# A change to a kernel

A Trainium2 kernel in Tile for eight cores. Each change is traced through the code before it is run; then its result is given, and at the end why.

## The inputs

From the reference program:

~~~python
D_MODEL = 1024
BATCH = 1
SEQ = 256
DEPTH = 2
HEAD_DIM = 64
N_ATTN_HEADS = D_MODEL // HEAD_DIM
N_DIFF_HEADS = N_ATTN_HEADS // 4
DIL_GROUPS = ((128, 1), (512, 4), (2048, 16))
HEADS_PER_DIL = (N_ATTN_HEADS - N_DIFF_HEADS) // len(DIL_GROUPS)
N_DIL_HEADS = HEADS_PER_DIL * len(DIL_GROUPS)
DIL_WIDTH = N_DIL_HEADS * HEAD_DIM
DIFF_QK_DIM = HEAD_DIM // 2
DIFF_QK_WIDTH = N_DIFF_HEADS * 2 * DIFF_QK_DIM
DIFF_V_WIDTH = N_DIFF_HEADS * HEAD_DIM
ATTN_IN_WIDTH = 3 * DIL_WIDTH + 2 * DIFF_QK_WIDTH + DIFF_V_WIDTH
ATTN_SPLITS = [DIL_WIDTH, 2 * DIL_WIDTH, 3 * DIL_WIDTH,
               3 * DIL_WIDTH + DIFF_QK_WIDTH, 3 * DIL_WIDTH + 2 * DIFF_QK_WIDTH]
BLOCK = 128
HGRN_HEADS = 8
HGRN_EXPAND = 128
HGRN_FORGET_DIM = HGRN_HEADS * HGRN_EXPAND
HGRN_VDIM = D_MODEL // HGRN_HEADS
HGRN_CHUNK = 64
HGRN_IN_WIDTH = 2 * HGRN_FORGET_DIM + 2 * D_MODEL
D_FF = 2816
N_EXPERTS = 8
TOP_K = 2
D_FF_EXPERT = 3584
N_EVEN = (DEPTH + 1) // 2
N_ODD = DEPTH // 2
def setup_float32(seed: int = 0) -> dict:
    key = jax.random.key(0)
    ks = iter(jax.random.split(key, 40))
    nrm = lambda shape, scale: jax.random.normal(next(ks), shape, F32) * scale
    gain = lambda shape: 1.0 + nrm(shape, 0.02)
    D, E, O = D_MODEL, N_EVEN, N_ODD
    return {
        "x": nrm((BATCH, SEQ, D), 1.0),
        "attn_norm": gain((E, D)),
        "attn_w_in": nrm((E, D, ATTN_IN_WIDTH), D ** -0.5),
        "dil_q_gain": gain((E, HEAD_DIM)),
        "dil_k_gain": gain((E, HEAD_DIM)),
        "diff_q_gain": gain((E, DIFF_QK_DIM)),
        "diff_k_gain": gain((E, DIFF_QK_DIM)),
        "diff_lambda_q1": nrm((E, DIFF_QK_DIM), 0.1),
        "diff_lambda_k1": nrm((E, DIFF_QK_DIM), 0.1),
        "diff_lambda_q2": nrm((E, DIFF_QK_DIM), 0.1),
        "diff_lambda_k2": nrm((E, DIFF_QK_DIM), 0.1),
        "diff_out_gain": gain((E, HEAD_DIM)),
        "attn_w_out": nrm((E, D, D), D ** -0.5),
        "ffn_norm": gain((E, D)),
        "ffn_w_gate": nrm((E, D, D_FF), D ** -0.5),
        "ffn_w_up": nrm((E, D, D_FF), D ** -0.5),
        "ffn_w_down": nrm((E, D_FF, D), D_FF ** -0.5),
        "hgrn_norm": gain((O, D)),
        "hgrn_w_in": nrm((O, D, HGRN_IN_WIDTH), D ** -0.5),
        "hgrn_lb_logits": nrm((DEPTH, HGRN_FORGET_DIM), 0.5),
        "hgrn_out_gain": gain((O, HGRN_VDIM)),
        "hgrn_w_out": nrm((O, D, D), D ** -0.5),
        "moe_norm": gain((O, D)),
        "moe_w_router": nrm((O, D, N_EXPERTS), D ** -0.5),
        "moe_w_gate": nrm((O, N_EXPERTS, D, D_FF_EXPERT), D ** -0.5),
        "moe_w_up": nrm((O, N_EXPERTS, D, D_FF_EXPERT), D ** -0.5),
        "moe_w_down": nrm((O, N_EXPERTS, D_FF_EXPERT, D), D_FF_EXPERT ** -0.5),
    }
def setup_float32(seed=0):
    import zlib
    import numpy as np
    out = dict(_drawn_inputs(seed))
    spreads = {}
    factors = {'dil_q_gain': 3.86,
     'dil_k_gain': 2.762,
     'diff_q_gain': 3.966,
     'diff_k_gain': 3.127,
     'diff_lambda_q1': 2.787,
     'diff_lambda_k1': 8.0,
     'diff_out_gain': 2.781,
     'hgrn_out_gain': 2.766,
     'ffn_norm': 3.067,
     'moe_norm': 3.418}
    for name, (base, spread) in spreads.items():
        noise = np.random.default_rng([zlib.crc32(name.encode()), seed]).standard_normal(out[name].shape)
        drawn = base * np.exp(spread * noise) if base else spread * noise
        out[name] = __import__('jax').numpy.asarray(drawn.astype(out[name].dtype))
    for name, factor in factors.items():
        out[name] = (out[name] * factor).astype(out[name].dtype)
    return out
def setup_inputs():
    return {k: jnp.asarray(v).astype(jnp.bfloat16) for k, v in setup_float32(0).items()}
~~~

## The kernel

This version passes the check below. Parts that the changes do not touch are left out, as marked.

~~~python
import contextlib
import math
import numpy as np
import ml_dtypes
import concourse.bass as bass
from concourse import mybir
from concourse.kernels.custom_comms.mesh import tile_mesh_allgather_device, tile_mesh_alltoall_device
F32 = mybir.dt.float32
F16 = mybir.dt.float16
BF = mybir.dt.bfloat16
I32 = mybir.dt.int32
U16 = mybir.dt.uint16
AF = mybir.ActivationFunctionType
ALU = mybir.AluOpType
AX = mybir.AxisListType
ALL = ("core_a", "core_b", "hbm")
RG = [list(range(8))]
EPS = 1e-6
LAM_INIT = 0.8 - 0.6 * math.exp(-0.3 * 0)
def input_shard_spec():
    return {
        "attn_w_out": (None, None, ALL),
# ... lines 23 to 35 left out
BIG = 1e30
# ... lines 37 to 57 left out
    def __init__(self, base, size):
        self.o, self.end = base, base + size
    def __call__(self, nbytes):
        o = self.o
        self.o += (nbytes + 31) // 32 * 32
        assert self.o <= self.end, (self.o, self.end)
        return o
SZ = {F32: 4, F16: 2, BF: 2, I32: 4}
def kernel(tc, ins, outs):
# ... lines 67 to 73 left out
    TOTAL = P_SZ + X_SZ + E1_SZ + E2_SZ + GU_SZ
    bP = Bump(0, P_SZ)
# ... lines 76 to 79 left out
    with tc.sbuf_pool(name="sb", bufs=1) as pool, nc.allow_low_precision("fp16 activations"), nc.allow_non_contiguous_dma("weights"), contextlib.ExitStack() as es, tc.manual_schedule(engines={mybir.EngineType.PE, mybir.EngineType.Activation, mybir.EngineType.DVE, mybir.EngineType.SP}):
        def T(b, name, shape, dt):
            n = SZ[dt]
            for s in shape[1:]:
                n *= s
            return pool.tile(shape, dt, name=name, offset=b(n))
# ... lines 86 to 105 left out
        ssA = [T(bP, f"ssA{i}", [128, 8, 2], F32) for i in range(2)]
# ... lines 107 to 109 left out
        sst = T(bP, "sst", [128, 2], F32)
# ... lines 111 to 155 left out
        def colload(t, c, ap, p0, n):
            g.dma_start(out=t[p0:p0 + n, c:c + 1], in_=ap.rearrange("o d -> d o"))
# ... lines 158 to 179 left out
        def wload(out_, in_, probe, units=4):
            todo.append((out_, in_, probe, units))
        def pump(upto=None, hold=None):
            while todo and (upto is None or issued[0] < upto):
                out_, in_, probe, units = todo.pop(0)
                nc.sync.dma_start(out=out_, in_=in_)
                probes.append((probe, units))
                issued[0] += 1
                while sum(u for _, u in probes) >= 16:
                    nc.sync.value_load(probes.pop(0)[0])
            if hold is not None:
                nc.sync.value_load(hold.bitcast(I32))
# ... lines 192 to 197 left out
        def kload(t, src, n):
            for h in range(4):
                wload(t[:, 2 * h:2 * h + 2, :], src.rearrange("(k p) f -> p k f", p=128)[:, 2 * h:2 * h + 2, :], t[0:1, 2 * h + 1, n - 2:n].bitcast(I32), 3 if n < 512 else 4)
# ... lines 201 to 213 left out
        def load_gu(b):
            pair = []
            for j, src in enumerate((mg, mu)):
                t = pool.tile([128, 8, 512], BF, name=f"wgu{b}_{j}", offset=GU0 + (2 * b + j) * 8192)
                kload(t, src[:, b * 512:(b + 1) * 512], 512)
                pair.append(t)
            wgu.append(pair)
        wdn = []
        def load_dn(n):
            for i in range(len(wdn), len(wdn) + n):
                off = E20 + i * 2048 if i < 12 else E10 + (i - 12) * 2048 if i < 24 else GU0 + (i - 24) * 2048
                t = pool.tile([128, 4, 256], BF, name=f"wdn{i}", offset=off)
                f0, c0 = i % 7 * 512, i // 7 * 256
                wload(t[:], md[f0:f0 + 512, c0:c0 + 256].rearrange("(k p) d -> p k d", p=128), t[0:1, 3, 254:256].bitcast(I32))
                wdn.append(t)
# ... lines 229 to 237 left out
        epsc = T(bP, "epsc", [128, 1], F32)
        v.memset(epsc[:], EPS)
        psW = es.enter_context(tc.psum_pool(name="psW", bufs=1, reuse_waits="tile"))
        wps = psW.tile([128, 256], F32, name="wps")
        def warm(n):
            for _ in range(n):
                nc.tensor.matmul(wps[:], lhsT=wz[:, 0:128], rhs=wz[:], start=True, stop=True)
        def table(func):
            s.activation(tdum[0:1, 1:2], tdum[0:1, 0:1], func)
# ... lines 247 to 250 left out
        with tc.psum_pool(name="psA", bufs=1, reuse_waits="tile") as ps:
# ... lines 252 to 266 left out
            for i in range(2):
                pt = ps.tile([128, 8, 128], BF, name=f"ptx{i}", tag=f"b{i}")
# ... lines 269 to 287 left out
            pq = ps.tile([128, 256], F32, name="pq", tag="b2")
            pk = [ps.tile([128, n], F32, name=f"pk{i}", tag=("b3", "b0", "b1")[i]) for i, n in enumerate((256, 128, 128))]
            pv = [ps.tile([128, 256], F32, name=f"pv{t}", tag=("b4", "b2")[t]) for t in range(2)]
            def proj(o, t, s0, s1, c0, first, last):
                for z, hx in enumerate((hi, lo)):
                    for k in range(8):
                        nc.tensor.matmul(o[:, c0:c0 + (s1 - s0) * 64], lhsT=hx[:, k, t * 128:(t + 1) * 128], rhs=wqkv[:, k, s0:s1, :], start=first and k + z == 0, stop=last and k + z == 8)
                        if s0 == 0 and z == 0:
                            warm(1)
# ... lines 297 to 327 left out
            def gains():
                v.tensor_copy(gqb[0:64, 1:2], gqb[0:64, 0:1])
                v.tensor_copy(gkb[0:64, 1:2], gkb[0:64, 0:1])
                v.tensor_scalar(gcol[:], gqb[:], 0.125, None, ALU.mult)
                v.tensor_copy(gk32[:], gkb[:])
                v.tensor_scalar(gcol[64:128, 1:2], gqb[64:128, 1:2], 32.0 ** -0.5, None, ALU.mult)
                v.tensor_tensor(gcol[:], gcol[:], gk32[:], ALU.mult)
            def mkbias(i):
                v.tensor_scalar(bias[:, i, :], dist[:], par[:, i:i + 1], None, ALU.mult)
            norm(1, pk[0][:], 0, 5, lambda: v.tensor_scalar(dist[:, 128:256], dist[:, 128:256], par[:, 12:13], None, ALU.add))
            qT = T(bA, "qT", [128, 2, 128], F32)
            kT = T(bA, "kT", [128, 2, 256], F32)
            pqT = ps.tile([128, 2, 128], F32, name="pqT", tag="b5")
# ... lines 341 to 348 left out
            for f in (1, 0):
                s.activation(qT[:, f, :], pqT[:, f, :], AF.Copy, scale=gcol[:, f:f + 1])
            table(AF.Exp)
            vlist = [(t, z, k) for t in range(2) for z in range(2) for k in range(8)]
            def vproj(n):
                for t, z, k in vlist[:n]:
                    nc.tensor.matmul(pv[t][:], lhsT=(hi, lo)[z][:, k, t * 128:(t + 1) * 128], rhs=wqkv[:, k, 8:12, :], start=k + z == 0, stop=k + z == 8)
                del vlist[:n]
# ... lines 357 to 359 left out
            pkT = ps.tile([128, 2, 256], F32, name="pkT", tag="b6")
            def vscale(t):
                v.tensor_scalar(vs[:, t, :], pv[t][:], rsx[:, t:t + 1], None, ALU.mult)
# ... lines 363 to 369 left out
            sA = ps.tile([128, 512], F32, name="sA", tag="b0")
            sB = ps.tile([128, 256], F32, name="sB", tag="b3")
            sD = [ps.tile([128, 256], F32, name=f"sD{i}", tag=("b5", "b1")[i]) for i in range(2)]
# ... lines 373 to 379 left out
            for i in range(2):
                v.tensor_tensor_reduce(lamj[:], lamb[:, 2 * i, :], lamb[:, 2 * i + 1, :], 1.0, 0.0, ALU.mult, ALU.add, lam[:, i:i + 1])
            s.activation(lam[:], lam[:], AF.Exp)
            nlam = T(bA, "nlam", [128, 1], F32)
            g.tensor_tensor(nlam[:], lam[:, 1:2], lam[:, 0:1], ALU.subtract)
            g.tensor_scalar(nlam[:], nlam[:], -LAM_INIT, None, ALU.add)
            g.tensor_scalar(docol[64:128, :], dob[64:128, :], 1.0 - LAM_INIT, None, ALU.mult)
            nc.tensor.matmul(sD[0][:], lhsT=qT[64:96, 1, :], rhs=kT[64:96, 1, :], start=True, stop=True)
# ... lines 388 to 395 left out
            Z = T(bA, "Z", [128, 3], F32)
            for i in range(2):
                o = 768 + 256 * i
                v.tensor_tensor_reduce(sc[:, o:o + 256], sD[i][:], bias[:, 3, :], 1.0, -3e38, ALU.add, ALU.max, mx[:, 1 + i:2 + i])
                v.tensor_scalar(mx[:, 1 + i:2 + i], mx[:, 1 + i:2 + i], -1.0, None, ALU.mult)
                s.activation(Pm[:, o:o + 256], sc[:, o:o + 256], AF.Exp, bias=mx[:, 1 + i:2 + i], accum_out=Z[:, 1 + i:2 + i])
            v.tensor_tensor_reduce(sc[:, 512:768], sB[:], bias[:, 2, :], 1.0, -3e38, ALU.add, ALU.max, mx[:, 3:4])
            v.tensor_tensor_reduce(sc[:, 0:512], sA[:], bias[:, 0:2, :].rearrange("p a b -> p (a b)"), 1.0, -3e38, ALU.add, ALU.max, mx[:, 0:1])
            v.tensor_scalar(mx[:, 0:1], mx[:, 0:1], mx[:, 3:4], -1.0, ALU.max, ALU.mult)
            s.activation(vs[:, 0, :], pv[0][:], AF.Copy, scale=rsx[:, 0:1])
            s.activation(Pm[:, 0:768], sc[:, 0:768], AF.Exp, bias=mx[:, 0:1], accum_out=Z[:, 0:1])
            table(AF.Sqrt)
            v.reciprocal(Z[:, 1:3], Z[:, 1:3])
            v.tensor_tensor(Z[:, 2:3], Z[:, 2:3], nlam[:], ALU.mult)
            Pd = T(bA, "Pd", [128, 256], F16)
            v.tensor_scalar(Pd[:], Pm[:, 768:1024], Z[:, 1:2], None, ALU.mult)
            v.scalar_tensor_tensor(Pd[:], Pm[:, 1024:1280], Z[:, 2:3], Pd[:], ALU.mult, ALU.add)
            dg = T(bA, "dg", [128, 128], F16)
            v.reciprocal(Z[:, 0:1], Z[:, 0:1])
            v.tensor_scalar(dg[:], id16[:], Z[:, 0:1], None, ALU.mult)
            vscale(1)
            pp4 = [ps.tile([128, 2, 128], F32, name=f"ppt{b}", tag=("b5", "b1", "b6", "b0")[b]) for b in range(4)]
            PT = T(Bump(hi_off, 4096), "PT", [128, 8, 128], F16)
            pm = [ps.tile([128, 128], F32, name=f"pm{f}", tag=("b3", "b4")[f]) for f in range(2)]
            pm2 = [None]
            pd = ps.tile([128, 128], F32, name="pd", tag="b2")
# ... lines 422 to 424 left out
            def pvm(b):
                f, g2 = b // 2, b % 2
                if b == 2:
                    pm2[0] = ps.tile([128, 128], F32, name="pm2", tag="b0")
                for t in range(2):
                    nc.tensor.matmul((pm2[0] if b == 2 else pm[f])[g2 * 64:(g2 + 1) * 64, :], lhsT=vs[:, t, b * 64:(b + 1) * 64], rhs=PT[:, 2 * b + t, :], start=t == 0, stop=t == 1)
            def ptm(b):
                for t in range(2):
                    o = (0, 512, 256)[b] + t * 128
                    nc.tensor.matmul(pp4[b][:, t, :], lhsT=Pm[:, o:o + 128], rhs=dg[:], start=True, stop=True)
# ... lines 435 to 437 left out
            ptm(0)
            s.activation(PT[:, 0:2, :], pp4[0][:], AF.Copy)
            ptm(1)
            pvm(3)
            s.activation(sqd[64:128, :], pm[1][64:128, :], AF.Square, scale=0.125)
            v.tensor_copy(PT[:, 2:4, :], pp4[1][:])
            nc.tensor.matmul(pd[64:128, :], lhsT=one16[64:128, :], rhs=sqd[64:128, :], start=True, stop=True)
            s.activation(rd[64:128, :], pd[64:128, :], AF.Sqrt, bias=epsc[64:128, :])
            ptm(2)
            s.activation(PT[:, 4:6, :], pp4[2][:], AF.Copy)
            pvm(0)
            pvm(1)
            v.reciprocal(rd[64:128, :], rd[64:128, :])
            v.scalar_tensor_tensor(mixs[64:128, 1, :], pm[1][64:128, :], docol[64:128, :], rd[64:128, :], ALU.mult, ALU.mult)
            pvm(2)
            s.activation(mixs[:, 0, :], pm[0][:], AF.Copy)
            s.activation(mixs[0:64, 1, :], pm2[0][0:64, :], AF.Copy)
            v.tensor_copy(col[:], colb[:])
            v.tensor_copy(idw[:, 128:136], wrb[:])
        pump(23, mixs[0:1, 1, 0:2])
        tile_mesh_allgather_device(tc, hallA[:], mixs[:].rearrange("p f t -> p (f t)"), "R p f -> S p R f", replica_groups=RG, stream="a")
        def send_h(ph_, gc, h, hall, ss_in, upto):
# ... lines 460 to 462 left out
            pr = psS.tile([128, 2], F32, name="pssr", tag="prs")
            for t in range(2):
                nc.tensor.matmul(pr[:, t:t + 1], lhsT=hsq[:, t * 128:(t + 1) * 128], rhs=onesb[:, 0:1], start=True, stop=True)
            s.activation(sst[:], pr[:], AF.Copy)
            pump(upto, sst[0:1, 0:1])
            with tc.collective(replica_groups=RG, shared_outs=[hall[:], ss_in[:]], sems=2, stream="b") as cc:
                i1 = cc.remote_dma_broadcast_einops(hall[:], hgs[:], remote_sem=cc.sems[1], repeat="R p f -> S p R f")
                i0 = cc.remote_dma_broadcast_einops(ss_in[:], sst[:], remote_sem=cc.sems[0], repeat="R p f -> S p R f")
                cc.wait_inc(cc.sems[0], i0, acquire=[ss_in[:]])
                cc.wait_inc(cc.sems[1], i1, acquire=[hall[:]])
        def rstd_token(ss_in):
            v.tensor_reduce(rtok[:], ss_in[:].rearrange("p r t -> p t r"), AX.X, ALU.add)
            s.activation(rtok[:], rtok[:], AF.Sqrt, bias=epsc[:], scale=1.0 / 1024)
            v.reciprocal(rtok[:], rtok[:])
        def bcast_mm(ps_tile, col_, scr):
            v.tensor_copy(scr[:], col_[:].unsqueeze(2).to_broadcast([128, 2, 128]))
            for t in range(2):
                nc.tensor.matmul(ps_tile[:, t * 128:(t + 1) * 128], lhsT=scr[:, t, :], rhs=id32, start=True, stop=True)
        hsq_off = bP.o
        hsq = T(bP, "hsq", [128, 256], BF)
        g2row = T(Bump(hsq_off, 512), "g2row", [128, 128], F32)
        hg32 = hown[0]
        h3t = T(bP, "h3t", [128, 2, 128], F16)
        idp = T(bP, "idp", [128, 2, 128], F16)
        rstd = T(bP, "rstd", [128, 256], F32)
        rtok = T(bP, "rtok", [128, 2], F32)
        rex = T(bP, "rex", [128, 2, 128], F32)
        mm = T(bP, "mm", [128, 96], F32)
        cnti = T(bP, "cnti", [1, 2], I32)
        cntf = T(bP, "cntf", [1, 2], F32)
        sst_ = contextlib.ExitStack()
        psS = sst_.enter_context(tc.psum_pool(name="psS", bufs=1, reuse_waits="tile"))
        if True:
            with tc.psum_pool(name="psO", bufs=1, reuse_waits="tile") as ps:
                po = ps.tile([128, 256], F32, name="po")
# ... lines 498 to 500 left out
                for n in range(8):
                    h, f = n // 2, n % 2
                    nc.tensor.matmul(po[:], lhsT=wo[:, h, f, :], rhs=mixv[:, 2 * h:2 * h + 2, f, :], start=False, stop=n == 7)
                send_h(po, col[:, 0:1], hown[0], hallB, ssA[0], 26)
            for b in range(4, 7):
                load_gu(b)
            with tc.psum_pool(name="psF", bufs=1, reuse_waits="tile") as ps:
                FT = [(0, 128), (128, 128), (256, 96)]
# ... lines 509 to 512 left out
                warm(12)
                rstd_token(ssA[0])
                table(AF.Silu)
                prs = psS.tile([128, 256], F32, name="prs", tag="prs")
                pgt = []
                for i, (f0, fn) in enumerate(FT):
                    pg = [ps.tile([128, 256], F32, name=f"pg{i}{j}", tag=f"g{2 * (i % 2) + j}") for j in range(2)]
                    for j, w in enumerate((wfg, wfu)):
                        for k in range(8):
                            nc.tensor.matmul(pg[j][0:fn, :], lhsT=w[:, k, f0:f0 + fn], rhs=hallB[:, k, :], start=k == 0, stop=k == 7)
                        if i == 0 and j == 0:
                            bcast_mm(prs, rtok, rex)
                            s.activation(rstd[:], prs[:], AF.Copy)
                    t = gu[i % 2]
                    v.tensor_tensor(t[0][0:fn, :], pg[0][0:fn, :], rstd[0:fn, :], ALU.mult)
                    s.activation(sil[i % 2][0:fn, :], t[0][0:fn, :], AF.Silu)
                    v.tensor_tensor(t[1][0:fn, :], pg[1][0:fn, :], rstd[0:fn, :], ALU.mult)
                    v.tensor_tensor(hid[0:fn, i, :], sil[i % 2][0:fn, :], t[1][0:fn, :], ALU.mult)
                snd = T(bE2, "snd", [128, 8, 256], F16)
                pd2 = [ps.tile([128, 2, 256], F32, name=f"pd2{i}", tag=f"g{i}") for i in (2, 3, 0, 1)]
                def fdown(b, i0, i1):
                    for i in range(i0, i1):
                        for j in range(2):
                            f0, fn = FT[i]
                            d = 2 * b + j
                            nc.tensor.matmul(pd2[b][:, j, :], lhsT=wfd[0:fn, i, d * 128:(d + 1) * 128], rhs=hid[0:fn, i, :], start=i == 0 and j == 0, stop=i == 2 and j == 1)
# ... lines 539 to 542 left out
                fdown(1, 2, 3)
                s.activation(snd[:, 2:4, :], pd2[1][:], AF.Copy)
                fdown(2, 0, 3)
                v.tensor_copy(snd[:, 4:6, :], pd2[2][:])
                fdown(3, 0, 3)
                s.activation(snd[:, 6:8, :], pd2[3][:], AF.Copy)
                table(AF.Sqrt)
                pump(41, snd[0:1, 7, 0:2])
                tile_mesh_alltoall_device(tc, hallA[:], snd[:], replica_groups=RG, stream="a")
                load_dn(12)
                pr2 = ps.tile([128, 256], F32, name="pr2", tag="g0")
                nc.tensor.matmul(pr2[:], lhsT=id32, rhs=hown[0][:], start=True, stop=False)
                warm(14)
                for r in range(8):
                    nc.tensor.matmul(pr2[:], lhsT=id16[:], rhs=hallA[:, r, :], start=False, stop=r == 7)
                send_h(pr2, col[:, 1:2], hown[1], hallB, ssA[1], 44)
            with tc.psum_pool(name="psH", bufs=1, reuse_waits="tile") as ps:
                bH = Bump(E10, E1_SZ)
# ... lines 561 to 569 left out
                pg2 = ps.tile([128, 128], F32, name="pg2", tag="t3")
                warm(3)
                nc.tensor.matmul(pg2[:], lhsT=ones32[:], rhs=rex[:, 0, :], start=True, stop=True)
                v.tensor_copy(g2row[:], pg2[:])
                warm(3)
                rstd_token(ssA[1])
                table(AF.Sigmoid)
                s.activation(lb, lbv[:, 0:1], AF.Sigmoid)
                prs = psS.tile([128, 256], F32, name="prs2", tag="prs")
                pp = {a: ps.tile([128, 256], F32, name=f"pp{a}", tag=f"pp{a}") for a in (1, 0, 3)}
# ... lines 580 to 582 left out
                def proj(a):
                    for k in range(8):
                        nc.tensor.matmul(pp[a][:], lhsT=whi[:, k, a, :], rhs=hallB[:, k, :], start=k == 0, stop=k == 7)
                proj(1)
                bcast_mm(prs, rtok, rex)
                v.tensor_copy(raw[1][:], pp[1][:])
                v.tensor_scalar(olb, lb, -1.0, 1.0, ALU.mult, ALU.add)
                v.tensor_scalar(nolb, lb, -1.0, None, ALU.add)
                v.tensor_tensor(nrm[1][:], raw[1][:], prs[:], ALU.mult)
                v.tensor_copy(rstd[:], prs[:])
                proj(0)
                pvh = ps.tile([128, 2, 128], F32, name="pvh", tag="t1")
# ... lines 595 to 602 left out
                G = T(bH, "G", [128, 4, 2, 32], F32)
                R = T(bH, "R", [128, 4, 2, 32], F32)
                s.activation(sig[1][:], nrm[1][:], AF.Sigmoid)
                s1 = sig[1][:].rearrange("p (a b) -> p a b", a=8)
                s.activation(d1[:, :, 0:1], s1[:, :, 0:1], AF.Identity, scale=olb, bias=lb)
                v.tensor_scalar(d0[:].rearrange("p a b -> p (a b)"), sig[1][:], olb, lb, ALU.mult, ALU.add)
                v.memset(d0[:, :, 0:1], 0.0)
                s.activation(raw[0][:], pp[0][:], AF.Copy)
                g.tensor_tensor(nrm[0][:], raw[0][:], rstd[:], ALU.mult)
                s.activation(kk[:], sig[1][:], AF.Identity, scale=nolb, bias=olb)
                s.activation(sig[0][:], nrm[0][:], AF.Sigmoid)
                v.tensor_tensor_scan(G[:].rearrange("p a b c -> p (a b c)"), d0[:].rearrange("p a b -> p (a b)"), d1[:].rearrange("p a b -> p (a b)"), 0.0, ALU.mult, ALU.add)
                for t in range(2):
                    s.activation(vh[:, t, :], pvh[:, t, :], AF.Copy, scale=rtok[:, t:t + 1])
                g.tensor_tensor(qs[:], nrm[0][:], sig[0][:], ALU.mult)
                k4 = kk[:].rearrange("p (a b c) -> p a b c", a=4, b=2)
                q4 = qs[:].rearrange("p (a b c) -> p a b c", a=4, b=2)
                def bc(t, b):
                    return t[:, :, b, 31:32].to_broadcast([128, 4, 32])
                KT = T(bH, "KT", [128, 4, 2, 32], F32)
                QT = T(bH, "QT", [128, 4, 2, 32], F32)
                QE = T(bH, "QE", [128, 4, 2, 32], F16)
                QV = T(bH, "QV", [128, 3, 64], F16)
                KS = T(bH, "KS", [128, 4, 2, 32], F16)
# ... lines 627 to 631 left out
                v.tensor_tensor(dec2[:, :, 0], G[:, :, 0, 31], G[:, :, 1, 31], ALU.mult)
                v.reciprocal(R[:], G[:])
                v.tensor_tensor(dd[:], dec2[:, 1, 0:1], dec2[:, 2, 0:1], ALU.mult)
                g.tensor_tensor(QT[:], q4, G[:], ALU.mult)
# ... lines 636 to 644 left out
                psc2 = ps.tile([128, 2, 64], F32, name="psc2", tag="t2")
                pks = ps.tile([128, 2, 128], F16, name="pks", tag="t3")
# ... lines 647 to 650 left out
                kst = T(bH, "kst", [128, 2, 128], F16)
                s.activation(kst[:], pks[:], AF.Copy)
                s.activation(sig[3][:], nrm[3][:], AF.Sigmoid)
                table(AF.Sqrt)
                v.copy_predicated(PTm[:], cmask.rearrange("p (a b) -> p a b", a=2).bitcast(U16), psc2[:])
                S16 = T(bH, "S16", [128, 3, 128], F16)
                pka = ps.tile([128, 2, 128], F32, name="pka", tag="t1")
                pkb = ps.tile([128, 128], F32, name="pkb", tag="pp1")
# ... lines 659 to 664 left out
                po2 = [ps.tile([128, 2, 64], F32, name=f"po{i}", tag=("pp0", "t2")[i]) for i in range(2)]
# ... lines 666 to 675 left out
                pso = ps.tile([128, 2], F32, name="pso", tag="t1")
# ... lines 677 to 679 left out
                ro = T(bH, "ro", [128, 2], F32)
                s.activation(ro[:], pso[:], AF.Sqrt, bias=epsc[:], scale=1.0 / 128)
                sg = T(bH, "sg", [128, 256], F32)
                sg4, sig4 = (x_[:].rearrange("p (a b c) -> p a b c", a=2, b=2) for x_ in (sg, sig[3]))
                v.reciprocal(ro[:], ro[:])
                prb = ps.tile([128, 256], F32, name="prb", tag="pp1")
                bcast_mm(prb, ro, rex)
# ... lines 687 to 689 left out
                v.tensor_tensor(os_[:], sg[:], prb[:], ALU.mult)
                pump(62, os_[0:1, 0:2])
                tile_mesh_allgather_device(tc, hallA[:], os_[:], "R p f -> S p R f", replica_groups=RG, stream="a")
                load_dn(12)
                ph = ps.tile([128, 256], F32, name="ph", tag="t1")
                phT = [ps.tile([128, 128], F32, name=f"phT{t}", tag=("t2", "t3")[t]) for t in range(2)]
                pl = ps.tile([128, 2, 8], F32, name="pl", tag="pp0")
                hgT = hgs[:].rearrange("p (t d) -> p t d", t=2)
                plw = T(bP, "plw", [128, 2, 8], F32)
                for t in range(2):
                    nc.tensor.matmul(phT[t][:], lhsT=hown[1][:, t * 128:(t + 1) * 128], rhs=id32, start=True, stop=False)
                nc.tensor.matmul(ph[:], lhsT=id32, rhs=hown[1][:], start=True, stop=False)
                def h2T(t):
                    for r in range(8):
                        nc.tensor.matmul(phT[t][:], lhsT=hallA[:, r, t * 128:(t + 1) * 128], rhs=who[:, r, :], start=False, stop=r == 7)
                warm(10)
                for r in range(8):
                    nc.tensor.matmul(ph[:], lhsT=who[:, r, :], rhs=hallA[:, r, :], start=False, stop=r == 7)
                v.tensor_scalar(hg32[:], ph[:], col[:, 2:3], None, ALU.mult)
                h2T(0)
                for t in range(2):
                    nc.tensor.matmul(pl[:, t, :], lhsT=hg32[:, t * 128:(t + 1) * 128], rhs=idw[:, 128:136], start=True, stop=True)
                h2T(1)
                v.tensor_tensor(hgT[:, 0, :], phT[0][:], g2row[:], ALU.mult)
                s.activation(rex[:, 0, :], phT[0][:], AF.Square, accum_out=sst[:, 0:1])
                v.tensor_copy(plw[:], pl[:])
                v.tensor_tensor(hgT[:, 1, :], phT[1][:], g2row[:], ALU.mult)
                s.activation(rex[:, 1, :], phT[1][:], AF.Square, accum_out=sst[:, 1:2])
                for t in range(2):
                    s.activation(h3t[:, t, :], phT[t][:], AF.Copy)
            bM = Bump(X0, X_SZ)
            hidm = T(bM, "hidm", [128, 28, 256], BF)
            xe = [T(bM, f"xe{k}", [128, 2, 256], BF) for k in range(4)]
            sel_off = bM.o
            sel = T(bM, "sel", [128, 2, 256], BF)
            selg = T(bM, "selg", [128, 2, 256], BF)
            sg2 = T(bM, "sg2", [128, 2, 256], BF)
            hallT = hallB[:].rearrange("p (t r) d2 -> p t r d2", t=2).rearrange("p t r (q d) -> p t (r q) d", q=2)
            hb = hallT.bitcast(BF)
            sst_.close()
            ps = sst_.enter_context(tc.psum_pool(name="psM", bufs=1, reuse_waits="tile"))
            pgs = [ps.tile([128, 2, 256], F32, name=f"pgm{i}") for i in range(4)]
            if True:
                pump(67, sst[0:1, 0:1])
                with tc.collective(replica_groups=RG, shared_outs=[hallT, L9[:], ssA[0][:]], sems=3, stream="b") as cc:
                    i0 = cc.remote_dma_broadcast_einops(L9[:], plw[:].rearrange("p t e -> p (t e)"), remote_sem=cc.sems[0], repeat="R p f -> S p R f")
                    i1 = cc.remote_dma_broadcast_einops(hallT, hgT, remote_sem=cc.sems[1], repeat="R p t d -> S p t R d")
                    i2 = cc.remote_dma_broadcast_einops(ssA[0][:], sst[:], remote_sem=cc.sems[2], repeat="R p f -> S p R f")
                    cc.wait_inc(cc.sems[0], i0, acquire=[L9[:]])
                    cc.wait_inc(cc.sems[2], i2, acquire=[ssA[0][:]])
                    cc.wait_inc(cc.sems[1], i1, acquire=[hallT])
                pump()
                pxr = [ps.tile([128, 2, 256], F32, name=f"pxr{i}", tag=f"r{i}") for i in range(2)]
                for p_ in pgs + pxr:
                    for j in range(2):
                        nc.tensor.matmul(p_[:, j, :], lhsT=wz[:, 0:128], rhs=wz[:], start=True, stop=True)
                lg = mm[:, 0:16].rearrange("p (t e) -> p t e", t=2)
                v.tensor_reduce(mm[:, 0:16], L9[:].rearrange("p r f -> p f r"), AX.X, ALU.add)
                L = mm[:, 20:36].rearrange("p (a b) -> p a b", a=2)
                M8 = mm[:, 36:52].rearrange("p (a b) -> p a b", a=2)
                t16 = mm[:, 52:68].rearrange("p (a b) -> p a b", a=2)
                own, gate, rt, rtr = mm[:, 68:70], mm[:, 70:72], mm[:, 72:74], mm[:, 74:76]
                pos = mm[:, 76:79]
                v.tensor_tensor(t16, lg, par[:, 4:12].unsqueeze(1).to_broadcast([128, 2, 8]), ALU.mult)
                v.tensor_reduce(own, t16, AX.X, ALU.add)
                for t in range(2):
                    v.max(M8[:, t, :], lg[:, t, 0:8])
                v.tensor_tensor(rt, own, M8[:, :, 1], ALU.is_ge)
                rtb = T(bP, "rtb", [128, 2], BF)
                v.tensor_copy(rtb[:], rt)
                ppos = ps.tile([128, 4], F32, name="ppos", tag="tr")
                nc.tensor.matmul(ppos[:, 0:1], lhsT=triU, rhs=rtb[:, 0:1], start=True, stop=True)
                nc.tensor.matmul(ppos[:, 1:2], lhsT=onesb[:], rhs=rtb[:, 0:1], start=True, stop=False)
                nc.tensor.matmul(ppos[:, 1:2], lhsT=triU, rhs=rtb[:, 1:2], start=False, stop=True)
                nc.tensor.matmul(ppos[:, 2:3], lhsT=onesb[:], rhs=rtb[:, 0:1], start=True, stop=False)
                nc.tensor.matmul(ppos[:, 2:3], lhsT=onesb[:], rhs=rtb[:, 1:2], start=False, stop=True)
                v.tensor_copy(pos, ppos[:, 0:3])
                v.tensor_scalar(cnti[:, 0:1], ppos[0:1, 2:3], 1.0, 256.0, ALU.max, ALU.min)
                v.tensor_scalar(cntf[:, 0:1], pos[0:1, 2:3], 128.5, 127.0, ALU.is_gt, ALU.mult)
                v.tensor_scalar(cnti[:, 1:2], cntf[:, 0:1], 1.0, None, ALU.add)
                warm(15)
                for t in range(2):
                    v.tensor_scalar(sel[:, t, :], ctab[:, 128:384], pos[:, t:t + 1], rt[:, t:t + 1], ALU.is_equal, ALU.mult)
                rstd_token(ssA[0])
                table(AF.Silu)
                for t in range(2):
                    v.tensor_scalar(hb[:, t, :, :], hallT[:, t, :, :], rtok[:, t:t + 1], None, ALU.mult)
                nreg = nc.tensor.value_load(cnti[0:1, 0:1], min_val=1, max_val=256)
                sr = nc.tensor.shape_register(0)
                nreg2 = nc.tensor.value_load(cnti[0:1, 1:2], min_val=1, max_val=128)
                sr2 = nc.tensor.shape_register(1)
                nc.tensor.move_shape([sr], [[(1, nreg)]])
                nc.tensor.move_shape([sr2], [[(1, nreg2)]])
                for k2 in range(4):
                    pxe = pxr[k2] if k2 < 2 else pgs[k2]
                    for j in range(2):
                        k = 2 * k2 + j
                        for t in range(2):
                            nc.tensor.matmul(pxe[:, j, :].shape_from_register(sr), lhsT=hb[:, t, k, :], rhs=sel[:, t, :].shape_from_register(sr), start=t == 0, stop=t == 1)
                    if k2 % 2 == 0:
                        v.tensor_copy(xe[k2][:], pxe[:])
                    else:
                        s.activation(xe[k2][:], pxe[:], AF.Copy)
                warm(3)
                v.tensor_tensor(mm[:, 80:82], M8[:, :, 0], M8[:, :, 1], ALU.add)
                v.scalar_tensor_tensor(mm[:, 82:84], own, 2.0, mm[:, 80:82], ALU.mult, ALU.subtract)
                v.tensor_tensor(mm[:, 82:84], mm[:, 82:84], rtok[:], ALU.mult)
                s.activation(gate, mm[:, 82:84], AF.Tanh, scale=0.5)
                v.tensor_scalar(gate, gate, 0.5, 0.5, ALU.mult, ALU.add)
                v.tensor_tensor(gate, gate, rt, ALU.mult)
                for t in range(2):
                    v.tensor_scalar(selg[:, t, :], ctab[:, 128:384], pos[:, t:t + 1], gate[:, t:t + 1], ALU.is_equal, ALU.mult)
        if True:
            NB = 4
            silm = [T(bP, f"silm{i}", [128, 256], BF) for i in range(2)]
            for f in range(28):
                pg = pgs[f % NB]
                b, fo = f // 4, (f % 4) * 128
                order = [(j, k) for j in range(2) for k in range(8)] if f else [(j, 2 * k2 + i) for k2 in range(4) for j in range(2) for i in range(2)]
                for m, (j, k) in enumerate(order):
                    nc.tensor.matmul(pg[:, j, :].shape_from_register(sr), lhsT=wgu[b][j][:, k, fo:fo + 128], rhs=xe[k // 2][:, k % 2, :].shape_from_register(sr), start=m == 0 or (f > 0 and k == 0), stop=m == 15 or (f > 0 and k == 7))
                s.activation(silm[f % 2][:], pg[:, 0, :], AF.Silu)
                v.tensor_tensor(hidm[:, f, :], silm[f % 2][:], pg[:, 1, :], ALU.mult)
                if f == 3:
                    load_dn(4)
                    pump()
                    nc.tensor.matmul(wps[:, 0:8], lhsT=id16[:], rhs=hallA[:, 0, 0:8], start=True, stop=True)
                if f == 4:
                    for i in range(2):
                        v.tensor_scalar(idp[:, i, :], idb, par[:, 10 + i:11 + i], None, ALU.mult)
            pst = ps.tile([128, 2, 256], BF, name="pst", tag="tr")
            for t in range(2):
                for st in range(2):
                    nc.tensor.transpose(pst[:, st, t * 128:(t + 1) * 128], selg[:, t, st * 128:(st + 1) * 128], idb)
            v.tensor_copy(sg2[:], pst[:])
            PARTS = ((0, 1, 2, 3), (4, 5), (6, 7))
            bS = Bump(X0 + 14336, 4096)
            sndm = [T(bS, f"sndm{i}", [128, 8, 2, 16 * len(d_)], F16) for i, d_ in enumerate(PARTS)]
            bY = Bump(sel_off, 2048)
            yT = [T(bY, f"yT{i}", [128, 256], BF) for i in range(2)]
            ys = [T(bY, f"ys{i}", [128, 2, 128], BF) for i in range(2)]
            bR, bF = Bump(hallA_off, 4096), Bump(hallB_off, 4096)
            rcv = [T(bR, f"rcv{i}", [128, 8, 32 * len(d_)], F16) for i, d_ in enumerate(PARTS)]
            fin = [T(bF, f"fin{i}", [128, 2, 8, 16 * len(d_)], BF) for i, d_ in enumerate(PARTS)]
            fo_ = [T(bP, f"fo{i}", [128, 2, 16 * len(d_)], BF) for i, d_ in enumerate(PARTS)]
            def down(d, f0=0, f1=28):
                py = pgs[d % 2][:, 0, :]
                for f in range(f0, f1):
                    nc.tensor.matmul(py.shape_from_register(sr), lhsT=wdn[d // 2 * 7 + f // 4][:, f % 4, d % 2 * 128:d % 2 * 128 + 128], rhs=hidm[:, f, :].shape_from_register(sr), start=f == 0, stop=f == 27)
                if f1 == 28:
                    if d == 7:
                        s.activation(yT[1][:], py, AF.Copy)
                    else:
                        v.tensor_copy(yT[d % 2][:], py)
            ptrs = [ps.tile([128, 2, 128], F32, name=f"ptr{i}", tag=("tr", "r1")[i]) for i in range(2)]
            for p_ in ptrs:
                nc.tensor.matmul(p_[:, 1, :], lhsT=wz[:, 0:128], rhs=wz[:, 0:128], start=True, stop=True)
            def wide(ap, st):
                return ap.shape_from_register(sr2) if st else ap
            def slotmajor(d):
                ptr = ptrs[d % 2]
                for st in range(2):
                    nc.tensor.matmul(wide(ptr[:, st, :], st), lhsT=yT[d % 2][:, st * 128:(st + 1) * 128], rhs=wide(idb, st), start=True, stop=True)
                if d == 7:
                    v.tensor_copy(ys[d % 2][:], ptr[:])
                else:
                    s.activation(ys[d % 2][:], ptr[:], AF.Copy)
            def residual(d):
                for t in range(2):
                    nc.tensor.matmul(pgs[2 + d % 2][:, 0, t * 128:(t + 1) * 128], lhsT=idp[:, d - 6, :], rhs=h3t[:, t, :], start=t == 0, stop=False)
            def scatter(d):
# ... lines 861 to 865 left out
                P_ = [psc3[:, 0, t * 128:(t + 1) * 128] for t in range(2)]
# ... lines 867 to 869 left out
                if d < 6:
                    for t in range(2):
                        v.scalar_tensor_tensor(o[:, :, t, :], h3t[:, t, :].rearrange("p (s j) -> p s j", s=ns), par[:, 4 + d:5 + d], P_[t].rearrange("p (s j) -> p s j", s=ns), ALU.mult, ALU.add)
                else:
                    o_, i_ = o.rearrange("p s t j -> p t s j"), psc3[:, 0, :].rearrange("p (t s j) -> p t s j", t=2, s=ns)
                    if d == 6:
                        v.tensor_copy(o_, i_)
                    else:
                        s.activation(o_, i_, AF.Copy)
            def send(i):
                tile_mesh_alltoall_device(tc, rcv[i][:], sndm[i][:].rearrange("p s t j -> p s (t j)"), replica_groups=RG, stream=f"x{i}")
            def finish(i):
                n = 32 * len(PARTS[i])
                pr3 = ps.tile([128, 128], F32, name="pr3", tag="r0")
                for r in range(8):
                    nc.tensor.matmul(pr3[:, 0:n], lhsT=id16[:], rhs=rcv[i][:, r, :], start=r == 0, stop=r == 7)
                v.tensor_copy(fo_[i][:].rearrange("p t j -> p (t j)"), pr3[:, 0:n])
                tile_mesh_allgather_device(tc, fin[i][:], fo_[i][:], "R p t j -> S p t R j", replica_groups=RG, stream=f"y{i}")
                c0, c1 = PARTS[i][0] * 128, (PARTS[i][-1] + 1) * 128
                nc.sync.dma_start(out=out[0].rearrange("(t p) d -> p t d", p=128)[:, :, c0:c1], in_=fin[i][:].rearrange("p t r j -> p t (r j)"))
# ... lines 890 to 918 left out
~~~

## The check

Each version is built for the chip and then run in the instruction-level simulator with its race detector on. The run must end, and the outputs must be finite and agree with the reference within bounds. A version can fail by a data race, a semaphore race, a deadlock, NaN or inf, wrong values, a read of memory that it has not written, or a refusal by the build. The simulator fills memory that was never written with NaN and refuses most reads of bytes that still belong to an earlier tile. Tile gives a tile its slot at its first write; tiles of one tag take their slots in the order in which the code first writes them, while other ready work may be reordered; a deadlock over slots is found when the kernel is built. The race detector takes semaphore waits and drains, with what follows from them, as order. Queue order serves between TensorE's matmuls and transposes, except in the row-tile case below; on another engine it does not order a compute instruction's write after an earlier compute instruction's read, whatever the distance. It also counts as data races, when nothing orders them, two engines on one PSUM bank and 32-partition quadrant, reads included; two matmuls from different row tiles of one tiling mode into one bank and quadrant; and two Pool instructions in which different Q7 cores both read or both write the same 16 partitions, the cores being counted from each operand's start partition. A wait on an engine's compute instruction covers its earlier compute instructions. Most reads of SBUF or PSUM bytes last written under another tensor's name are refused, padding included.

## Change 1, to the kernel above

~~~diff
--- before.py
+++ after.py
@@ -707,13 +707,13 @@
                     nc.tensor.matmul(ph[:], lhsT=who[:, r, :], rhs=hallA[:, r, :], start=False, stop=r == 7)
                 v.tensor_scalar(hg32[:], ph[:], col[:, 2:3], None, ALU.mult)
                 h2T(0)
+                h2T(1)
                 for t in range(2):
                     nc.tensor.matmul(pl[:, t, :], lhsT=hg32[:, t * 128:(t + 1) * 128], rhs=idw[:, 128:136], start=True, stop=True)
-                h2T(1)
                 v.tensor_tensor(hgT[:, 0, :], phT[0][:], g2row[:], ALU.mult)
                 s.activation(rex[:, 0, :], phT[0][:], AF.Square, accum_out=sst[:, 0:1])
+                v.tensor_tensor(hgT[:, 1, :], phT[1][:], g2row[:], ALU.mult)
                 v.tensor_copy(plw[:], pl[:])
-                v.tensor_tensor(hgT[:, 1, :], phT[1][:], g2row[:], ALU.mult)
                 s.activation(rex[:, 1, :], phT[1][:], AF.Square, accum_out=sst[:, 1:2])
                 for t in range(2):
                     s.activation(h3t[:, t, :], phT[t][:], AF.Copy)
@@ -730,7 +730,7 @@
             ps = sst_.enter_context(tc.psum_pool(name="psM", bufs=1, reuse_waits="tile"))
             pgs = [ps.tile([128, 2, 256], F32, name=f"pgm{i}") for i in range(4)]
             if True:
-                pump(67, sst[0:1, 0:1])
+                pump(67)
                 with tc.collective(replica_groups=RG, shared_outs=[hallT, L9[:], ssA[0][:]], sems=3, stream="b") as cc:
                     i0 = cc.remote_dma_broadcast_einops(L9[:], plw[:].rearrange("p t e -> p (t e)"), remote_sem=cc.sems[0], repeat="R p f -> S p R f")
                     i1 = cc.remote_dma_broadcast_einops(hallT, hgT, remote_sem=cc.sems[1], repeat="R p t d -> S p t R d")
@@ -738,48 +738,53 @@
                     cc.wait_inc(cc.sems[0], i0, acquire=[L9[:]])
                     cc.wait_inc(cc.sems[2], i2, acquire=[ssA[0][:]])
                     cc.wait_inc(cc.sems[1], i1, acquire=[hallT])
-                pump()
                 pxr = [ps.tile([128, 2, 256], F32, name=f"pxr{i}", tag=f"r{i}") for i in range(2)]
                 for p_ in pgs + pxr:
                     for j in range(2):
                         nc.tensor.matmul(p_[:, j, :], lhsT=wz[:, 0:128], rhs=wz[:], start=True, stop=True)
                 lg = mm[:, 0:16].rearrange("p (t e) -> p t e", t=2)
                 v.tensor_reduce(mm[:, 0:16], L9[:].rearrange("p r f -> p f r"), AX.X, ALU.add)
+                pump(0, mm[0:1, 0:1])
+                pump()
                 L = mm[:, 20:36].rearrange("p (a b) -> p a b", a=2)
                 M8 = mm[:, 36:52].rearrange("p (a b) -> p a b", a=2)
                 t16 = mm[:, 52:68].rearrange("p (a b) -> p a b", a=2)
                 own, gate, rt, rtr = mm[:, 68:70], mm[:, 70:72], mm[:, 72:74], mm[:, 74:76]
                 pos = mm[:, 76:79]
                 v.tensor_tensor(t16, lg, par[:, 4:12].unsqueeze(1).to_broadcast([128, 2, 8]), ALU.mult)
+                v.max(M8[:, 0, :], lg[:, 0, 0:8])
                 v.tensor_reduce(own, t16, AX.X, ALU.add)
-                for t in range(2):
-                    v.max(M8[:, t, :], lg[:, t, 0:8])
+                v.max(M8[:, 1, :], lg[:, 1, 0:8])
+                rtb = T(bP, "rtb", [128, 2], BF)
+                v.tensor_tensor(rtb[:], own, M8[:, :, 1], ALU.is_ge)
                 v.tensor_tensor(rt, own, M8[:, :, 1], ALU.is_ge)
-                rtb = T(bP, "rtb", [128, 2], BF)
-                v.tensor_copy(rtb[:], rt)
                 ppos = ps.tile([128, 4], F32, name="ppos", tag="tr")
                 nc.tensor.matmul(ppos[:, 0:1], lhsT=triU, rhs=rtb[:, 0:1], start=True, stop=True)
                 nc.tensor.matmul(ppos[:, 1:2], lhsT=onesb[:], rhs=rtb[:, 0:1], start=True, stop=False)
                 nc.tensor.matmul(ppos[:, 1:2], lhsT=triU, rhs=rtb[:, 1:2], start=False, stop=True)
                 nc.tensor.matmul(ppos[:, 2:3], lhsT=onesb[:], rhs=rtb[:, 0:1], start=True, stop=False)
                 nc.tensor.matmul(ppos[:, 2:3], lhsT=onesb[:], rhs=rtb[:, 1:2], start=False, stop=True)
+                v.tensor_scalar(cnti[:, 0:1], ppos[0:1, 2:3], 1.0, 256.0, ALU.max, ALU.min)
                 v.tensor_copy(pos, ppos[:, 0:3])
-                v.tensor_scalar(cnti[:, 0:1], ppos[0:1, 2:3], 1.0, 256.0, ALU.max, ALU.min)
-                v.tensor_scalar(cntf[:, 0:1], pos[0:1, 2:3], 128.5, 127.0, ALU.is_gt, ALU.mult)
-                v.tensor_scalar(cnti[:, 1:2], cntf[:, 0:1], 1.0, None, ALU.add)
                 warm(15)
+                v.tensor_reduce(rtok[:], ssA[0][:].rearrange("p r t -> p t r"), AX.X, ALU.add)
+                s.activation(rtok[:], rtok[:], AF.Sqrt, bias=epsc[:], scale=1.0 / 1024)
                 for t in range(2):
                     v.tensor_scalar(sel[:, t, :], ctab[:, 128:384], pos[:, t:t + 1], rt[:, t:t + 1], ALU.is_equal, ALU.mult)
-                rstd_token(ssA[0])
+                    if t == 0:
+                        v.reciprocal(rtok[:], rtok[:])
                 table(AF.Silu)
                 for t in range(2):
                     v.tensor_scalar(hb[:, t, :, :], hallT[:, t, :, :], rtok[:, t:t + 1], None, ALU.mult)
+                ve = {}
+                for e in (v, s):
+                    ne = e.value_load(cnti[0:1, 0:1], min_val=1, max_val=256)
+                    ve[e] = [e.shape_register(i) for i in range(2)]
+                    e.move_shape([ve[e][0]], [[(256, 2), (1, ne)]])
+                    e.move_shape([ve[e][1]], [[(1, ne)]])
                 nreg = nc.tensor.value_load(cnti[0:1, 0:1], min_val=1, max_val=256)
                 sr = nc.tensor.shape_register(0)
-                nreg2 = nc.tensor.value_load(cnti[0:1, 1:2], min_val=1, max_val=128)
-                sr2 = nc.tensor.shape_register(1)
                 nc.tensor.move_shape([sr], [[(1, nreg)]])
-                nc.tensor.move_shape([sr2], [[(1, nreg2)]])
                 for k2 in range(4):
                     pxe = pxr[k2] if k2 < 2 else pgs[k2]
                     for j in range(2):
@@ -787,9 +792,9 @@
                         for t in range(2):
                             nc.tensor.matmul(pxe[:, j, :].shape_from_register(sr), lhsT=hb[:, t, k, :], rhs=sel[:, t, :].shape_from_register(sr), start=t == 0, stop=t == 1)
                     if k2 % 2 == 0:
-                        v.tensor_copy(xe[k2][:], pxe[:])
+                        v.tensor_copy(xe[k2][:].shape_from_register(ve[v][0]), pxe[:].shape_from_register(ve[v][0]))
                     else:
-                        s.activation(xe[k2][:], pxe[:], AF.Copy)
+                        s.activation(xe[k2][:].shape_from_register(ve[s][0]), pxe[:].shape_from_register(ve[s][0]), AF.Copy)
                 warm(3)
                 v.tensor_tensor(mm[:, 80:82], M8[:, :, 0], M8[:, :, 1], ALU.add)
                 v.scalar_tensor_tensor(mm[:, 82:84], own, 2.0, mm[:, 80:82], ALU.mult, ALU.subtract)
@@ -802,13 +807,15 @@
         if True:
             NB = 4
             silm = [T(bP, f"silm{i}", [128, 256], BF) for i in range(2)]
+            for t_ in silm:
+                g.memset(t_[:], 0.0)
             for f in range(28):
                 pg = pgs[f % NB]
                 b, fo = f // 4, (f % 4) * 128
                 order = [(j, k) for j in range(2) for k in range(8)] if f else [(j, 2 * k2 + i) for k2 in range(4) for j in range(2) for i in range(2)]
                 for m, (j, k) in enumerate(order):
                     nc.tensor.matmul(pg[:, j, :].shape_from_register(sr), lhsT=wgu[b][j][:, k, fo:fo + 128], rhs=xe[k // 2][:, k % 2, :].shape_from_register(sr), start=m == 0 or (f > 0 and k == 0), stop=m == 15 or (f > 0 and k == 7))
-                s.activation(silm[f % 2][:], pg[:, 0, :], AF.Silu)
+                s.activation(silm[f % 2][:].shape_from_register(ve[s][1]), pg[:, 0, :].shape_from_register(ve[s][1]), AF.Silu)
                 v.tensor_tensor(hidm[:, f, :], silm[f % 2][:], pg[:, 1, :], ALU.mult)
                 if f == 3:
                     load_dn(4)
@@ -817,6 +824,11 @@
                 if f == 4:
                     for i in range(2):
                         v.tensor_scalar(idp[:, i, :], idb, par[:, 10 + i:11 + i], None, ALU.mult)
+            v.tensor_scalar(cntf[:, 0:1], pos[0:1, 2:3], 128.5, 127.0, ALU.is_gt, ALU.mult)
+            v.tensor_scalar(cnti[:, 1:2], cntf[:, 0:1], 1.0, None, ALU.add)
+            nreg2 = nc.tensor.value_load(cnti[0:1, 1:2], min_val=1, max_val=128)
+            sr2 = nc.tensor.shape_register(1)
+            nc.tensor.move_shape([sr2], [[(1, nreg2)]])
             pst = ps.tile([128, 2, 256], BF, name="pst", tag="tr")
             for t in range(2):
                 for st in range(2):
@@ -832,15 +844,17 @@
             rcv = [T(bR, f"rcv{i}", [128, 8, 32 * len(d_)], F16) for i, d_ in enumerate(PARTS)]
             fin = [T(bF, f"fin{i}", [128, 2, 8, 16 * len(d_)], BF) for i, d_ in enumerate(PARTS)]
             fo_ = [T(bP, f"fo{i}", [128, 2, 16 * len(d_)], BF) for i, d_ in enumerate(PARTS)]
+            for i in range(2):
+                g.memset(yT[i][:], 0.0)
             def down(d, f0=0, f1=28):
                 py = pgs[d % 2][:, 0, :]
                 for f in range(f0, f1):
                     nc.tensor.matmul(py.shape_from_register(sr), lhsT=wdn[d // 2 * 7 + f // 4][:, f % 4, d % 2 * 128:d % 2 * 128 + 128], rhs=hidm[:, f, :].shape_from_register(sr), start=f == 0, stop=f == 27)
                 if f1 == 28:
                     if d == 7:
-                        s.activation(yT[1][:], py, AF.Copy)
+                        s.activation(yT[1][:].shape_from_register(ve[s][1]), py.shape_from_register(ve[s][1]), AF.Copy)
                     else:
-                        v.tensor_copy(yT[d % 2][:], py)
+                        v.tensor_copy(yT[d % 2][:].shape_from_register(ve[v][1]), py.shape_from_register(ve[v][1]))
             ptrs = [ps.tile([128, 2, 128], F32, name=f"ptr{i}", tag=("tr", "r1")[i]) for i in range(2)]
             for p_ in ptrs:
                 nc.tensor.matmul(p_[:, 1, :], lhsT=wz[:, 0:128], rhs=wz[:, 0:128], start=True, stop=True)
~~~

### Trace

1. The hunks, in order.
 - h2T: `h2T(1)` moves before the two `pl` matmuls, and the `hgT[:, 1, :]` product moves before `plw`. Touches `phT[1]` (tag t3), `pl` (pp0), `hgT`.
 - `pump(67, sst[0:1, 0:1])` becomes `pump(67)`.
 - The bare `pump()` moves behind the `L9` reduction, preceded by `pump(0, mm[0:1, 0:1])`.
 - Routing: the `max` calls are split around `own`. `rtb` comes straight from the comparison, `cnti[:, 0:1]` is written before `pos`, and `rstd_token` is inlined with its reciprocal between the two `sel` writes.
 - Registers: DVE and ACT each load the count and set two shape registers. PE's `nreg2`/`sr2` and the writes of `cntf` and `cnti[:, 1:2]` move behind the 28-trip loop.
 - `xe`, `silm` and `yT` are written for only the count of columns. Pool memsets are added for `silm` and `yT`.

2. h2T order. PE now writes phT[0], phT[1], then pl. `phT` is on t2 and t3, `pl` on pp0, and `ph` on t1: four tags, so no slot changes its order. Each `phT[t]` group opens with `start=True` and closes at r == 7, with nothing else open in its bank. Could DVE and ACT now meet on one bank? The order is DVE on phT[0], ACT Square on phT[0], DVE on phT[1], DVE on pl, ACT on phT[1]. Per bank the readers keep their previous sequence, and Tile orders same-bank pairs of two engines. `h3t` still comes last.

3. `pump(67)` without a hold. The hold was `nc.sync.value_load(hold.bitcast(I32))`: a read into a register that nothing uses. Did it protect a buffer? The wdn tiles 12 to 23 lie at E10, over the bH tiles, and a DMA into them needs those tiles released. That wait belongs to the DMA, which already stood ahead of the value_load in the queue. The collective reads `plw`, `hgT` and `sst`, each with its own recorded dependency. Dropping the hold changes the time at which SP continues, not an ordering that data rests on.

4. `pump(0, mm[0:1, 0:1])`. The loop condition is `issued[0] < 0`, false at once, so no DMA goes out. Then SP loads four bytes of F32 `mm` as I32. Their writer is `v.tensor_reduce(mm[:, 0:16], ...)`, one line above, so the bytes are written under that name. Can SP and the rest wait in a circle? SP waits for DVE, DVE waits for L9, and L9 waits for peers' remote DMAs. All of these stand earlier in program order than the load. The weights still in `todo` are not read by the gate arithmetic; apart from the probe loads that `pump()` itself makes, their first readers are the expert matmuls, which follow `pump()` in the text. No cycle is visible.

5. Routing arithmetic. `own` is complete before either comparison. M8[:, 0, :] and M8[:, 1, :] are both written before `M8[:, :, 1]` is read. `rtb` as BF16 holds 0 or 1 exactly, under the low-precision allowance. `rt` is written from the same operands and is needed by `sel`. `ppos[0:1, 2:3]` closes before the reads. `cnti` is clamped to 1..256 in partition 0, as before.

6. Inlined rstd. DVE reduces into `rtok`, ACT takes Sqrt in place, DVE writes sel[0], DVE takes the reciprocal, DVE writes sel[1]. `sel` reads `pos` and `rt`, not `rtok`. The `hb` scaling follows the reciprocal, so it gets 1/rms. The Silu table request follows the Sqrt on ACT. The value is unchanged.

7. Shape registers on DVE and ACT. Each engine loads `cnti[0:1, 0:1]` after its DVE write; ACT waits across engines, and DVE's same-engine read is a recorded dependency. Register 0 is `[(256, 2), (1, ne)]`. Do both operands have those steps? `xe[k2]` is [128, 2, 256] and `pxe` is [128, 2, 256], each with element steps 256 and 1, so one register serves both. Register 1 is `[(1, ne)]`, for the single free dimension of `silm`, `pg[:, 0, :]`, `yT` and `py`. Partitions stay in dim 0. Outputs are BF16 in SBUF and the input is F32 in PSUM, legal for both engines. The Trainium skill does not say whether these engines accept shape registers; the call form is the one PE uses.

8. Unwritten columns of `xe`. With count 64, say, `xe[0]` gets columns 0..63 of both j, and 64..255 stay whatever X0 held. The readers are `xe[k // 2][:, k % 2, :].shape_from_register(sr)`, and sr counts the same `cnti[0:1, 0:1]`. They read 64 columns. No full-width read of `xe` is printed.

9. `silm` and `hidm`. At f = 0, ACT writes 64 columns of silm[0]; then DVE reads all 256 of `silm` and of `pg[:, 1, :]`. Columns 64..255 of silm hold 0.0 from `g.memset(t_[:], 0.0)`, which covers all 256 under the same name. The PSUM tail was written by the `wz` matmuls over `pgs + pxr`, both j, before any shaped matmul. At f = 1 silm[1] has its own memset. At f = 2 silm[0] is rewritten to 64 and its tail stays zero; f = 27 uses silm[1] in the same way. Finite times zero gives a zero tail, and `down` reads only nr columns of `hidm` anyway. Pool is outside the manual schedule, but ACT's overlapping write and DVE's read depend on the memset.

10. `yT` memsets. `bY` starts at sel_off, so yT[0] and yT[1] cover the 1024 bytes of `sel`, and ys covers `selg`. Does the memset strike `sel` while it is read? The last readers of `sel` are the `pxe` matmuls; those of `selg` are the `pst` transposes. yT overlays only `sel`, and the first write of each yT, now on Pool, waits for that release. PE's finish there does not depend on Pool's memset, so no circle forms. The two memsets start at partition 0, so each Q7 core keeps its own 16 partitions.

11. Full reads of `yT`. `slotmajor` takes `yT[d % 2][:, st * 128:(st + 1) * 128]` as stationary, all 128 columns for both st. With count 64 the columns past 63 come from the memset. For d = 0, 2, 4, 6 on yT[0] the same 64 columns are rewritten; d = 7 uses ACT's register with the same count. Zero is what the old full copy brought from the PSUM tail, so the slot rows agree.

12. The late `sr2`. `cntf` reads `pos[0:1, 2:3]`, column 78 of `mm`; the writes in between go to 80..83 and 70..71, so it survives. `cnti[:, 1:2]` is 1 or 128. PE's `nreg2` load and `move_shape` precede the first `wide` call. Column 0 of `cnti` is not rewritten. The lines of `scatter` and `ctab` left out cannot be seen to depend on the moved names.

13. Space. No tile is added; `rtb` is allocated by the same call in the same order within bP. The bumps are unchanged.

14. Weighing. No fault was found in the printed lines. The riskiest access is the full-width read of partly written `yT` and `silm`, which the two Pool memsets cover. What remains is the use of shape registers on ACT and DVE, a refusal by the build being the likeliest failure there. The forecast is that the check passes.

Verdict before the run: it passes the check (chance of passing: 80 in 100).

### Result

The version passed the check.

## Why change 1 passed

A near version read memory that it had not written, or went out of bounds:

~~~text
concourse.bass_interp.WorkerFailure: Worker process crashed during simulation: 1 (exit code 1), 2 (exit code 1), 3 (exit code 1), 4 (exit code 1), 5 (exit code 1), 6 (exit code 1), 7 (exit code 1), 8 (exit code 1)
Worker 1 raised RuntimeError: Attempt to read data for sbuf tensor silm0_1589 (id: 181) accessed memory that's partially uninitialized
(The other workers' errors are in this exception's `raised`, and on stderr.)
~~~

From that version to this one:

~~~diff
--- before.py
+++ after.py
@@ -808,4 +808,6 @@
             NB = 4
             silm = [T(bP, f"silm{i}", [128, 256], BF) for i in range(2)]
+            for t_ in silm:
+                g.memset(t_[:], 0.0)
             for f in range(28):
                 pg = pgs[f % NB]
@@ -844,5 +846,5 @@
             fo_ = [T(bP, f"fo{i}", [128, 2, 16 * len(d_)], BF) for i, d_ in enumerate(PARTS)]
             for i in range(2):
-                v.memset(yT[i][:], 0.0)
+                g.memset(yT[i][:], 0.0)
             def down(d, f0=0, f1=28):
                 py = pgs[d % 2][:, 0, :]
~~~

The place where it could most easily have broken is `silm`. After the change ACT writes only part of each tile: `s.activation(silm[f % 2][:].shape_from_register(ve[s][1]), ...)` fills as many columns as the routed count. DVE still reads the whole tile: `v.tensor_tensor(hidm[:, f, :], silm[f % 2][:], pg[:, 1, :], ALU.mult)`. With a count below 256 the tail of `silm` would have no writer.

`for t_ in silm: g.memset(t_[:], 0.0)` gives those columns a value under the tile's own name before the loop, and later trips rewrite only the counted columns.

The near version lacks exactly that pair of lines, and its message names the tile: `sbuf tensor silm0_1589` "accessed memory that's partially uninitialized". The deciding rule, that most reads of never-written memory are refused, comes from the check's text and this message. The other difference, `v.memset(yT[i][:], 0.0)` against `g.memset(yT[i][:], 0.0)`, moves the `yT` fill from one engine to another; both versions fill it, so it does not explain the message.

The full reads of `yT` in `slotmajor` rest on that fill in the same way. `xe` needs none, since its printed readers use `sr`, loaded from the same `cnti[0:1, 0:1]`.

On a chip. No chip run of this version is shown, and a pass in the simulator leaves that open.

The trace in hindsight. Step 9 decided it: it set the counted write of `silm` against the full read and found the memset that fills the rest; step 11 did the same for `yT`. Step 12 holds on recount: `cntf` is 1 or 0 times 127.0 and 1.0 is added, so `cnti[:, 1:2]` is 1 or 128, and `pos` being 76:79, its last column is column 78 of `mm`. Step 3 is loose in one clause: only the DMAs up to the count of 67 stood ahead of the value_load, and any left to the bare `pump()` stood behind it; its conclusion stands, since each DMA carries its own wait. No step's conclusion is false. The pass settles step 7's doubt: the build accepts shape registers on ACT and DVE. Step 10's order of the Pool memset after the last reads of `sel` rested on Tile's slot handling, and the run bears it out. Step 12 touched left-out lines of `scatter`.

To carry over. When a write is narrowed to a runtime count, list every later read of that tile: each should stay within that count, or the remaining columns that it reads should be written first under the same tile's name.
